# A change to a kernel

A Trainium2 kernel in Tile. Each change is traced through the code before it is run; then its result is given, and at the end why.

## The inputs

From the reference program:

~~~python
D_MODEL = 1024
BATCH = 1
SEQ = 256
DEPTH = 2
N_EVEN = (DEPTH + 1) // 2
N_ODD = DEPTH // 2
POOL_WINDOWS = (2, 4, 8, 16)
POOL_GROUPS = len(POOL_WINDOWS)
POOL_GROUP_DIM = D_MODEL // POOL_GROUPS
SSM_EXPAND = 2
SSM_D_INNER = SSM_EXPAND * D_MODEL
SSM_HEAD_DIM = 64
SSM_N_HEADS = SSM_D_INNER // SSM_HEAD_DIM
SSM_N_GROUPS = 8
SSM_HEADS_PER_GROUP = SSM_N_HEADS // SSM_N_GROUPS
SSM_D_STATE = 128
SSM_CONV = 4
SSM_CHUNK = 128
SSM_BC_DIM = SSM_N_GROUPS * SSM_D_STATE
SSM_CONV_DIM = SSM_D_INNER + 2 * SSM_BC_DIM
SSM_IN_DIM = SSM_D_INNER + SSM_CONV_DIM + SSM_N_HEADS
D_FF_DENSE = 2816
N_EXPERTS = 8
TOP_K = 2
D_FF_EXPERT = 3584
NORM_EPS = 1e-6
SSM_NORM_EPS = 1e-5
DT_MIN = 1e-3
DT_MAX = 1e-1
kernel_name = "hybrid_pool_ssd_moe_trunk"
_drawn_inputs = setup_inputs
def setup_inputs(seed: int = 0) -> dict:
    key = jax.random.key(seed)
    ks = jax.random.split(key, 32)
    f32 = jnp.float32
    def nrm(k, shape, fan_in):
        return jax.random.normal(k, shape, f32) * (fan_in ** -0.5)
    def gain(k, shape):
        return 1.0 + 0.1 * jax.random.normal(k, shape, f32)
    dt0 = jnp.exp(jax.random.uniform(ks[14], (N_ODD, SSM_N_HEADS), f32)
                  * (np.log(DT_MAX) - np.log(DT_MIN)) + np.log(DT_MIN))
    dt_bias = dt0 + jnp.log(-jnp.expm1(-dt0))
    return {
        "x": jax.random.normal(ks[0], (BATCH, SEQ, D_MODEL), f32),
        "pool_norm_w": gain(ks[1], (N_EVEN, D_MODEL)),
        "pool_w": nrm(ks[2], (N_EVEN, POOL_GROUPS, POOL_GROUP_DIM, POOL_GROUP_DIM), POOL_GROUP_DIM),
        "pool_scale": 0.5 + 0.05 * jax.random.normal(ks[3], (N_EVEN, D_MODEL), f32),
        "dense_norm_w": gain(ks[4], (N_EVEN, D_MODEL)),
        "dense_w_gate": nrm(ks[5], (N_EVEN, D_MODEL, D_FF_DENSE), D_MODEL),
        "dense_w_up": nrm(ks[6], (N_EVEN, D_MODEL, D_FF_DENSE), D_MODEL),
        "dense_w_down": nrm(ks[7], (N_EVEN, D_FF_DENSE, D_MODEL), D_FF_DENSE),
        "ssd_norm_w": gain(ks[8], (N_ODD, D_MODEL)),
        "ssd_w_in": nrm(ks[9], (N_ODD, D_MODEL, SSM_IN_DIM), D_MODEL),
        "ssd_conv_w": 0.5 * jax.random.normal(ks[10], (N_ODD, SSM_CONV, SSM_CONV_DIM), f32),
        "ssd_conv_b": 0.02 * jax.random.normal(ks[11], (N_ODD, SSM_CONV_DIM), f32),
        "ssd_dt_bias": dt_bias,
        "ssd_a_log": jnp.log(jax.random.uniform(ks[12], (N_ODD, SSM_N_HEADS), f32, 1.0, 16.0)),
        "ssd_d": gain(ks[13], (N_ODD, SSM_N_HEADS)),
        "ssd_gate_norm_w": gain(ks[15], (N_ODD, SSM_D_INNER)),
        "ssd_w_out": nrm(ks[16], (N_ODD, SSM_D_INNER, D_MODEL), SSM_D_INNER),
        "moe_norm_w": gain(ks[17], (N_ODD, D_MODEL)),
        "moe_w_router": nrm(ks[18], (N_ODD, D_MODEL, N_EXPERTS), D_MODEL),
        "moe_w_gate": nrm(ks[19], (N_ODD, N_EXPERTS, D_MODEL, D_FF_EXPERT), D_MODEL),
        "moe_w_up": nrm(ks[20], (N_ODD, N_EXPERTS, D_MODEL, D_FF_EXPERT), D_MODEL),
        "moe_w_down": nrm(ks[21], (N_ODD, N_EXPERTS, D_FF_EXPERT, D_MODEL), D_FF_EXPERT),
        "final_norm_w": gain(ks[22], (D_MODEL,)),
    }
def setup_inputs(seed=0):
    import zlib
    import numpy as np
    out = dict(_drawn_inputs(seed))
    spreads = {}
    factors = {}
    for name, (base, spread) in spreads.items():
        noise = np.random.default_rng([zlib.crc32(name.encode()), seed]).standard_normal(out[name].shape)
        drawn = base * np.exp(spread * noise) if base else spread * noise
        out[name] = __import__('jax').numpy.asarray(drawn.astype(out[name].dtype))
    for name, factor in factors.items():
        out[name] = (out[name] * factor).astype(out[name].dtype)
    return out
~~~

## The kernel

This version passes the check below. Parts that the changes do not touch are left out, as marked.

~~~python
from contextlib import ExitStack
import concourse.bass as bass
import concourse.tile as tile
from concourse import mybir
from concourse._compat import with_exitstack
F32 = mybir.dt.float32
F32R = mybir.dt.float32r
BF16 = mybir.dt.bfloat16
I32 = mybir.dt.int32
AF = mybir.ActivationFunctionType
ALU = mybir.AluOpType
AX = mybir.AxisListType
P = 128
D = 1024
T = 256
WINDOWS = (2, 4, 8, 16)
NFD = 11
NPAIR = 4
NE = 8
NFB = 7
NEG = -1e30
C_PN, C_GN, C_CB, C_CW, C_DTB, C_AL, C_MN, C_RT = 0, 8, 24, 56, 184, 185, 186, 194
C_ID = 258
C_IOTA, C_INV, C_TRI8 = C_ID + 128, C_ID + 256, C_ID + 260
NCOL = C_ID + 324
B_ID, B_NEG, B_TRI, B_ONE, B_SEL = 0, 128, 256, 384, 512
NBF = 544
NU = 17
NQ = 9
NQA = 15
NU2 = 5
NHT = 2
HALF = P // 2
NWARM = 12
NWARM2 = 3
class Stream:
    def __init__(self, nc, unit, chunks):
        self.nc, self.chunks = nc, chunks
        self.pools, self.of, self.cur, self.total, self.clock = [], {}, [], 0, 0
        self.add_pool(unit, NU)
        self.nd = self.ns = self.nu = 0
        self.raw, self.parts = {}, {}
        self.used = self.live = self.reserve = 0
        self.look, self.hold = 2, 1
    def add_pool(self, pool, n):
        self.pools.append((pool, [0] * n))
        self.total += n
    def get(self, shape, dt=F32):
        self.used += 1
        assert self.used <= self.total, "units"
        pool, times = min((p for p in self.pools if p[1]), key=lambda p: p[1][0])
        times.pop(0)
        t = pool.tile(shape, dt, tag="u", name="u")
        self.of[id(t)] = (t, times)
        return t
    def put(self, *tiles):
        for t in tiles:
            self.clock += 1
            self.of.pop(id(t))[1].append(self.clock)
            self.used -= 1
    def pump(self, to=1 << 30):
        while self.nd < min(len(self.chunks), to):
            if self.total - self.used <= max(0, self.look + self.hold - self.live) + 1 + self.reserve:
                break
            src, scale = self.chunks[self.nd]
            t = self.get([P, src.shape[-1]])
            self.nc.sync.dma_start(t, src)
            self.raw[self.nd] = t
            self.nd += 1
    def ahead(self, to):
        while self.ns < min(to, len(self.chunks)):
            i = self.ns
            src, scale = self.chunks[i]
            n = src.shape[-1]
            if i not in self.raw:
                self.pump(i + 1)
            raw = self.raw.pop(i)
            hi, lo = self.get([P, n], F32R), self.get([P, n], F32R)
            if i == 0:
# ... lines 80 to 84 left out
                self.rest = lambda: (self.nc.vector.tensor_sub(lo[:, D:], raw[:, D:], hi.bitcast(F32)[:, D:]),
                                     self.put(raw))
            elif scale is None:
                self.nc.scalar.activation(hi, raw, AF.Copy)
                self.nc.vector.tensor_sub(lo, raw, hi.bitcast(F32))
            else:
                for p, s in enumerate(range(0, n, D)):
                    c, w = slice(s, s + D), scale[p]
                    self.nc.scalar.activation(hi[:, c], raw[:, c], AF.Copy, scale=w)
# ... lines 94 to 101 left out
    def next(self, k, look=None):
        self.ahead(self.nu + 1 + (self.look if look is None else look))
        hi, lo = self.parts.pop(self.nu)
        self.cur.append((hi, lo))
        self.nu += 1
        return (hi.rearrange("p (k f) -> p k f", k=k), lo.rearrange("p (k f) -> p k f", k=k))
    def done(self, n=1):
        for _ in range(n):
            self.put(*self.cur.pop(0))
        self.live -= n
        self.pump()
@with_exitstack
def trunk_kernel(ctx, tc, x, cols, bands, cbf, rows, dskip, poolw, dgate, dup, ddown, wdt, wxbc, wz, wout,
                 mgate, mup, mdown, out, stop=None):
    nc = tc.nc
    cst = ctx.enter_context(tc.tile_pool(name="cst", bufs=1))
    unit = ctx.enter_context(tc.tile_pool(name="unit", bufs=NU))
    qp = ctx.enter_context(tc.tile_pool(name="qp", bufs=NQ))
    sm = ctx.enter_context(tc.tile_pool(name="sm", bufs=1))
    psA = ctx.enter_context(tc.tile_pool(name="psA", bufs=4, space=bass.MemoryType.PSUM))
    psB = ctx.enter_context(tc.tile_pool(name="psB", bufs=4, space=bass.MemoryType.PSUM))
    ctx.enter_context(tc.manual_schedule())
    mm, act, dve, pool = nc.tensor.matmul, nc.scalar.activation, nc.vector, nc.gpsimd
    def pa(shape=(P, 512), dt=F32):
        return psA.tile(list(shape), dt, tag="a", name="a")
    one_tag = []
    def pb(shape=(P, 512), dt=F32):
        if one_tag:
            return pa(shape, dt)
        return psB.tile(list(shape), dt, tag="b", name="b")
    def q(shape=(P, 512), dt=F32):
        return qp.tile(list(shape), dt, tag="q", name="q")
    small_n = [0]
    def small(shape, dt=F32, bufs=1):
        small_n[0] += 1
        return sm.tile(list(shape), dt, name=f"s{small_n[0]}")
    xs = cst.tile([P, 2, D], F32, name="xs")
    col = cst.tile([P, NCOL], F32, name="col")
    cb = cst.tile([P, NBF], BF16, name="cb")
    rowp = ctx.enter_context(tc.tile_pool(name="rowp", bufs=1))
    def row(i, eng=None, pool=None):
        t = (pool or rowp).tile([P, D], F32, tag="row", name="row")
        (eng or nc.scalar).dma_start(t, bass.AP(tensor=rows.tensor, offset=rows.offset + i * D,
                                                ap=[[0, P], [1, D]]))
        return t
    core_scope = ctx.enter_context(ExitStack())
    padp = core_scope.enter_context(tc.tile_pool(name="padp", bufs=1))
    qap = core_scope.enter_context(tc.tile_pool(name="qap", bufs=NQA))
    def qa(shape=(P, 512), dt=F32):
        return qap.tile(list(shape), dt, tag="qa", name="qa")
    xv = x.rearrange("(t p) d -> p t d", p=P)
    for t in range(2):
        nc.sync.dma_start(xs[:, t], xv[:, t])
    dsk = cst.tile([P, 32], F32, name="dsk")
    chunks = [(poolw, None)]
# ... lines 157 to 162 left out
    for j in range(NPAIR):
        bc, xx = [wxbc[8 + j], wxbc[12 + j]], [wxbc[2 * j], wxbc[2 * j + 1]]
        order += [wz[0], wz[1], wdt] + bc + xx if j == 0 else [wz[2 * j]] + bc + [wz[2 * j + 1]] + xx
    chunks += [(a, None) for a in order]
    for o in range(8):
        chunks.append((wout[o], [col[:, C_GN + 2 * o + e:C_GN + 2 * o + e + 1] for e in range(2)]))
    nbs = NE * NFB
    def gu(src, b):
        return [(src[b // NFB, b % NFB, h], None) for h in range(2)]
# ... lines 172 to 179 left out
    st = Stream(nc, unit, chunks)
    U, free = st.get, st.put
    ident = col[:, C_ID:C_ID + P]
    iota1 = col[:, C_IOTA:C_IOTA + P]
    eps6 = cst.tile([P, 1], F32, name="eps6")
    eps5 = cst.tile([P, 1], F32, name="eps5")
    dve.memset(eps6, 1e-6)
    dve.memset(eps5, 1e-5)
    def table(f):
        act(small([P, 1]), eps6, f)
    def mean_square(src, junk, parts, h, on_act=True):
        c = slice(h * 512, (h + 1) * 512)
        if on_act:
            act(junk[:, c], src[:, c], AF.Square, accum_out=parts[:, h:h + 1])
        else:
            dve.scalar_tensor_tensor(junk[:, c], src[:, c], 1.0, src[:, c], op0=ALU.mult, op1=ALU.mult,
                                     accum_out=parts[:, h:h + 1])
    def rstd(parts):
        s1, rs = small([P, 1]), small([P, 1])
        dve.tensor_add(s1, parts[:, 0:1], parts[:, 1:2])
        act(s1, s1, AF.Sqrt, scale=1.0 / D, bias=eps6)
        dve.reciprocal(rs, s1)
        return rs
    def hilo(hi, lo, src):
        act(hi, src, AF.Copy)
        dve.tensor_sub(lo, src, hi.bitcast(F32))
    def norm(t, w, junk, add):
        parts = small([P, 2])
        for h in range(2):
            add(t, h)
            mean_square(xs[:, t], junk, parts, h)
        rs = rstd(parts)
        for h in range(2):
            c = slice(h * 512, (h + 1) * 512)
            dve.scalar_tensor_tensor(junk[:, c], xs[:, t, c], rs, w[:, c], op0=ALU.mult, op1=ALU.mult)
    def norm_T(t, junk, th, tl):
        for kk in range(2):
            ps = pb((P, 4, P))
            for k in range(4):
                nc.tensor.transpose(ps[:, k], junk[:, (4 * kk + k) * P:(4 * kk + k + 1) * P], ident)
            d = (slice(None), slice(4 * kk, 4 * kk + 4), slice(t * P, (t + 1) * P))
            hilo(th[d], tl[d], ps)
    def wst(ps, wh, wl, f, xh, xl, ks):
        n = len(ks)
        c = slice(f * P, (f + 1) * P)
        for i, k in enumerate(ks):
            mm(ps, wh[:, k, c], xh[:, k], start=i == 0, stop=False)
            mm(ps, wh[:, k, c], xl[:, k], start=False, stop=False)
        for i, k in enumerate(ks):
            mm(ps, wl[:, k, c], xh[:, k], start=False, stop=i == n - 1)
    between = []
    def rows_mm(acc, tiles, start, stop, by_half=False):
        n = len(tiles)
        ops = []
        for i, (lh, ll, wh, wl) in enumerate(tiles):
            ops += [(lh, wh, start and i == 0, False), (ll, wh, False, False)]
        for i, (lh, ll, wh, wl) in enumerate(tiles):
            ops.append((lh, wl, False, stop and i == n - 1))
        for hs in ((0,), (1,)) if by_half else ((0, 1),):
            for a, w, first, last in ops:
                for h in hs:
                    mm(acc[h], a, w[:, h * 512:(h + 1) * 512], start=first, stop=last)
                    if between:
                        between.pop(0)()
    def finish(src):
        for t in range(2):
            nc.sync.dma_start(out.rearrange("(t p) d -> p t d", p=P)[:, t], src[:, t])
    st.look = 4
# ... lines 248 to 263 left out
    pool.memset(warm, 0.0)
    wps = pa()
    for i in range(NWARM):
        mm(wps, warm[:, :P], warm[:, 512:], start=True, stop=True)
    parts2 = [small([P, 2]), small([P, 2])]
    sums, rs2 = [small([P, 1]) for t in range(2)], [small([P, 1]) for t in range(2)]
    def half(t, h):
        c = slice(h * 512, (h + 1) * 512)
        act(hh[:, t, c], xs[:, t, c], AF.Copy, scale=rs2[t])
        return lambda: dve.scalar_tensor_tensor(hl[:, t, c], xs[:, t, c], rs2[t], hh.bitcast(F32)[:, t, c],
                                                op0=ALU.mult, op1=ALU.subtract)
    def root(t):
        dve.tensor_add(sums[t], parts2[t][:, 0:1], parts2[t][:, 1:2])
        act(sums[t], sums[t], AF.Sqrt, scale=1.0 / D, bias=eps6)
    pool.tensor_copy(band[:, :, :144], bandb[:, :, :144])
    pool.tensor_copy(band[:, :, 256:384], bandb[:, :, 144:])
    for h in range(2):
        mean_square(xs[:, 0], xn[:, 0], parts2[0], h, h == 0)
    root(0)
    dve.reciprocal(rs2[0], sums[0])
    lows = [half(0, 0), half(0, 1)]
    mean_square(xs[:, 1], xn[:, 1], parts2[1], 0, False)
    lows[0]()
    mean_square(xs[:, 1], xn[:, 1], parts2[1], 1)
    root(1)
    lows[1]()
# ... lines 290 to 293 left out
    st.ahead(1)
    pps = [[pa((P, T)), pb((P, T))] for g in range(4)]
    for t in range(2):
        for g in range(4):
            for c in range(2):
                ch = slice((2 * g + c) * P, (2 * g + c + 1) * P)
                o = pps[g][c][:, t * P:]
                b = band[:, g, 256:384] if t else band[:, g, :256]
                mm(o, hh[:, t, ch], b, start=t == 0, stop=False)
                mm(o, hl[:, t, ch], b, start=False, stop=t == 1)
# ... lines 304 to 311 left out
    st.rest()
    free(bandu, band, hh, hl)
    pwh, pwl = st.next(8, 0)
    th, tl = U([P, 8, T], F32R), U([P, 8, T], F32R)
    acc = [[pa(), pa()] for t in range(2)]
    for i in range(NWARM2):
        mm(acc[0][0], warm[:, :P], warm[:, 512:], start=True, stop=True)
    def pool_y(t):
        for g in range(4):
            o = acc[t][g // 2][:, (g % 2) * 256:(g % 2) * 256 + 256]
            ph, pl = pTs[g]
            for c in range(2):
                l = slice(t * P, (t + 1) * P)
                mm(o, ph[:, c, l], pwh[:, 2 * g + c], start=c == 0, stop=False)
                mm(o, ph[:, c, l], pwl[:, 2 * g + c], start=False, stop=False)
                mm(o, pl[:, c, l], pwh[:, 2 * g + c], start=False, stop=c == 1)
    def add_pool(t, h):
        s = slice(h * 512, (h + 1) * 512)
        y = qa()
        if t:
            dve.tensor_mul(y, acc[t][h], w_scale[:, s])
        else:
            for i in range(2):
                g = slice(i * 256, i * 256 + 256)
                dve.scalar_tensor_tensor(y[:, g], acc[t][h][:, g], col[:, C_INV + 2 * h + i:C_INV + 2 * h + i + 1],
                                         w_scale[:, h * 512 + i * 256:h * 512 + i * 256 + 256],
                                         op0=ALU.mult, op1=ALU.mult)
        dve.tensor_add(xs[:, t, s], xs[:, t, s], y)
    def add_acc(t, h):
        s = slice(h * 512, (h + 1) * 512)
        dve.tensor_add(xs[:, t, s], xs[:, t, s], acc[t][h])
    if stop == "pool":
        for t in range(2):
            pool_y(t)
            for h in range(2):
                add_pool(t, h)
        return finish(xs)
    pool_y(0)
    norm(0, w_dense, xn[:, 0], add_pool)
# ... lines 351 to 354 left out
    def first_block(t):
        l = slice(t * P, (t + 1) * P)
        ps = pb((P, 2, 256))
        for i, (wh, wl) in enumerate(first):
            for k in range(8):
                a, b = th[:, k, l], tl[:, k, l]
                mm(ps[:, i], a, wh[:, k], start=k == 0, stop=False)
                mm(ps[:, i], a, wl[:, k], start=False, stop=False)
                mm(ps[:, i], b, wh[:, k], start=False, stop=k == 7)
        return ps
    def first_act(ps):
        sil = q((P, 256))
        act(sil, ps[:, 0], AF.Silu)
        dve.tensor_mul(sil, sil, ps[:, 1])
        return sil
# ... lines 370 to 379 left out
    st.done(2)
    acc = [[pa(), pa()] for t in range(2)]
    def down(f, parts, w=None, ts=(0, 1)):
        dh, dl = w or st.next(2)
        for t in ts:
            l = slice(t * P, (t + 1) * P)
            rows_mm(acc[t], [(parts[0][:, c, l], parts[1][:, c, l], dh[:, c], dl[:, c]) for c in range(2)],
                    f == 0, f == NFD - 1, f == NFD - 1)
        if w is None:
            st.done()
    parts = []
    st.look = 2
    for f in range(NFD):
        if f == NFD - 4:
            st.reserve = 5
        if f == NFD - 2:
            st.reserve, st.look = 4, 3
        hh, hl = q((P, 2, T), F32R), q((P, 2, T), F32R)
        if f:
            gps = pb((P, 2, T))
            wh, wl = st.next(8)
            for c in range(2):
# ... lines 402 to 404 left out
            act(sil, gps, AF.Silu)
            ups = pb((P, 2, T))
            wh, wl = st.next(8)
            for c in range(2):
                wst(ups[:, c], wh, wl, c, th, tl, range(8))
            st.done()
            if f == 1:
                ps = pb((P, 2, T))
                for t in range(2):
                    for c in range(2):
# ... lines 415 to 419 left out
        if 1 <= f < NFD - 1:
            down(f - 1, parts[f - 1])
    free(th, tl)
    table(AF.Sqrt)
    thz, tlz = U([P, 8, T], F32R), U([P, 8, T], F32R)
    st.reserve = 2
    last = [st.next(2, 2), st.next(2, 1)]
    for i in range(2):
        down(NFD - 2 + i, parts[NFD - 2 + i], last[i], (0,))
    if stop == "dense":
        for i in range(2):
            down(NFD - 2 + i, parts[NFD - 2 + i], last[i], (1,))
        for t in range(2):
            for h in range(2):
                add_acc(t, h)
        return finish(xs)
    norm(0, w_ssd, xn[:, 0], add_acc)
    down(NFD - 2, parts[NFD - 2], last[0], (1,))
# ... lines 438 to 441 left out
    norm(1, w_ssd, xn[:, 1], add_acc)
    st.reserve, st.look = 2, 2
    th, tl = thz, tlz
    nega = cst.tile([P, 1], F32, name="nega")
    nc.scalar.dma_start(dsk, bass.AP(tensor=dskip.tensor, offset=dskip.offset, ap=[[0, P], [1, 32]]))
    acs3 = padp.tile([96, T], BF16, name="acs3")
    tmaj = padp.tile([P, 2, P], F32, name="tmaj")
    def dt_part():
        wh, wl = st.next(8)
        dps = pb((P, T))
        wst(dps, wh, wl, 0, th, tl, range(8))
        st.done()
# ... lines 454 to 461 left out
        kc = small([P, 8])
        for i, k in enumerate(odd):
            pool.memset(kc[:, i:i + 1], 1.0 / k)
        pool.tensor_scalar(r, e, 2.0, None, op0=ALU.add)
# ... lines 466 to 502 left out
        yield
        ps = pa((P, 2, P))
        for c in range(2):
            nc.tensor.transpose(ps[:, c], stk[:, c * P:(c + 1) * P], ident)
        act(tmaj, ps, AF.Copy)
        yield
    def hb(what, c, j):
        o = what * 32 + 8 * j
        return tmaj[:, c, o:o + 8, None].to_broadcast([P, 8, 64])
    pads = [padp.tile([P, 2, T + 4], F32, name=f"pad{i}") for i in range(2)]
# ... lines 513 to 515 left out
    def xbc_chunk(ct0):
        wh, wl = st.next(8)
        ps = pb((P, 2, T))
        for c in range(2):
            wst(ps[:, c], wh, wl, c, th, tl, range(8))
# ... lines 521 to 534 left out
    def z_tile(zps, t, i, wh, wl):
        l = slice(t * P, (t + 1) * P)
        for k in range(4):
            mm(zps[t], th[:, 4 * i + k, l], wh[:, k], start=i == 0 and k == 0, stop=False)
            mm(zps[t], tl[:, 4 * i + k, l], wh[:, k], start=False, stop=False)
        for k in range(4):
            mm(zps[t], th[:, 4 * i + k, l], wl[:, k], start=False, stop=i == 1 and k == 3)
    def z_chunk(zps, i):
        wh, wl = st.next(4)
        for t in range(2):
            z_tile(zps, t, i, wh, wl)
        st.done()
    yT = {}
    ssq = cst.tile([P, 2, NPAIR], F32, name="ssq")
    def core(j, B, C, X, sz):
        bps = pa((P, 2, P))
        for i in range(2):
            nc.tensor.transpose(bps[:, i], B[:, i, 0:P], ident)
# ... lines 553 to 555 left out
        def x_tokens(c):
            ps = pa((P, 2, 2, P))
            for i in range(2):
                for s in range(2):
                    nc.tensor.transpose(ps[:, i, s], X[i][:, s, c * P:(c + 1) * P], ident)
            xt.append(qa((P, 8, 64)))
            act(xt[c].rearrange("p h d -> p (h d)"), ps.rearrange("p i s d -> p (i s d)"), AF.Copy)
        x_tokens(0)
        yield
        x_tokens(1)
        cbp = pa((P, 2, 2, P))
        for i in range(2):
            for c in range(2):
# ... lines 569 to 579 left out
        W = {}
        for c in range(2):
            for i in range(2):
                g = 2 * j + i
                ps = pa((P, 4, P))
                mm(ps, cb[:, B_ID:B_ID + P], cb[:, None, B_NEG:B_NEG + P].to_broadcast([P, 4, P]),
                   start=True, stop=False)
# ... lines 587 to 595 left out
            yield
        sps = pa((P, 2, 256))
        for i in range(2):
            mm(sps[:, i], bt[:, i], xde[:, 4 * i:4 * i + 4].rearrange("p h d -> p (h d)"), start=True, stop=True)
        S = qa((P, 2, 256))
        act(S, sps, AF.Copy)
        def diag(c):
            yps = pa((P, 8, 64))
            for h in range(8):
                mm(yps[:, h], W[h // 4, c][:, h % 4], xdt[c][:, h], start=True, stop=True)
            return yps
        def gated(c, eng):
            yf = xd[c].rearrange("p h d -> p (h d)")
            eng.tensor_mul(yf, yf, sz[c])
            return lambda: act(sz[c], yf, AF.Square, accum_out=ssq[:, c, j:j + 1])
# ... lines 611 to 613 left out
        yield
        ops = pa((P, 8, 64))
        for i in range(2):
            mm(ops[:, 4 * i:4 * i + 4].rearrange("p h d -> p (h d)"), C[:, i, P:], S[:, i], start=True, stop=True)
        yo = qa((P, 8, 64))
        dve.tensor_mul(yo, ops, hb(3, 1, j))
        pool.tensor_add(xd[1], xd[1], yo)
        square()
# ... lines 622 to 626 left out
        if j % 2 == 0:
            yT[j // 2] = (U([P, 8, T], F32R), U([P, 8, T], F32R))
        yh, yl = yT[j // 2]
        for t in range(2):
            ps = pa((P, 4, P))
            for k in range(4):
                nc.tensor.transpose(ps[:, k], xd[t].rearrange("p h d -> p (h d)")[:, k * P:(k + 1) * P], ident)
            d = (slice(None), slice(4 * (j % 2), 4 * (j % 2) + 4), slice(t * P, (t + 1) * P))
            hilo(yh[d], yl[d], ps)
        square()
    cores = {}
    def step(*js):
        for j in js:
            if j in cores:
                next(cores[j], None)
    for j in range(NPAIR):
        zps = [pb(), pb()]
        if j == 0:
            zw = [st.next(4, 1), st.next(4, 0)]
            for i in range(2):
                z_tile(zps, 0, i, *zw[i])
            norm_T(1, xn[:, 1], th, tl)
            free(xn)
            w_moe = row(3)
            for i in range(2):
# ... lines 652 to 654 left out
            next(dtg)
        else:
            z_chunk(zps, 0)
            if j == 1:
                next(dtg)
            step(j - 2)
        B = xbc_chunk(16 + 2 * j)
# ... lines 662 to 664 left out
        C = xbc_chunk(24 + 2 * j)
# ... lines 666 to 676 left out
        X = []
# ... lines 678 to 683 left out
        cores[j] = core(j, B, C, X, sz)
    free(th, tl)
    rtw = col[:, C_RT:C_RT + 64].rearrange("p (k e) -> p k e", k=8)
    pool.tensor_mul(rtw, rtw, col[:, C_MN:C_MN + 8, None].to_broadcast([P, 8, 8]))
    lg = small([P, 2, 8])
    def add_out(t, h):
        s = slice(h * 512, (h + 1) * 512)
        dve.scalar_tensor_tensor(xs[:, t, s], acc[t][h], rgr[:, t:t + 1], xs[:, t, s], op0=ALU.mult, op1=ALU.add)
    def route_x(t, h):
        s = slice(h * 512, (h + 1) * 512)
        xw = q()
        pool.tensor_mul(xw, xs[:, t, s], w_moe[:, s])
        act(hnh[:, t, s], xw, AF.Copy)
        return lambda eng: eng.tensor_sub(hnl[:, t, s], xw, hnh.bitcast(F32)[:, t, s])
    def route_T(t):
        xT = [q((P, 4, P)), q((P, 4, P))]
        for kk in range(2):
            ps = pa((P, 4, P))
            for k in range(4):
                nc.tensor.transpose(ps[:, k], xs[:, t, (4 * kk + k) * P:(4 * kk + k + 1) * P], ident)
            (act(xT[kk], ps, AF.Copy) if kk else dve.tensor_copy(xT[kk], ps))
        return xT
    def route_l(t, xT):
        lps = pa((P, 8))
        def part(k):
            return lambda: mm(lps, xT[k // 4][:, k % 4], rtw[:, k], start=k == 0, stop=k == 7)
        return lps, [part(k) for k in range(8)]
    def out_proj(o, w=None, ts=(0, 1), by_half=False):
        wh, wl = w or st.next(2)
        yh, yl = yT[o // 4]
        k = [(2 * o + e) % 8 for e in range(2)]
        for t in ts:
            l = slice(t * P, (t + 1) * P)
            rows_mm(acc[t], [(yh[:, k[e], l], yl[:, k[e], l], wh[:, e], wl[:, e]) for e in range(2)],
                    o == 0, o == 7, by_half)
        if w is None:
            st.done()
    tri8 = col[:, C_TRI8:C_TRI8 + 64].rearrange("p (a e) -> p a e", a=8)
# ... lines 722 to 724 left out
    def choose(t):
        other = lg[:, t, None, :].to_broadcast([P, 8, 8])
        own = lg[:, t, :, None].to_broadcast([P, 8, 8])
        dve.tensor_tensor(cgt[:, t], other, own, op=ALU.is_gt)
        dve.tensor_tensor(ceq[:, t], other, own, op=ALU.is_equal)
        dve.tensor_mul(ceq[:, t], ceq[:, t], tri8)
        dve.tensor_add(cgt[:, t], cgt[:, t], ceq[:, t])
        dve.tensor_reduce(rank[:, t], cgt[:, t], axis=AX.X, op=ALU.add)
        dve.tensor_scalar(selb[:, t], rank[:, t], 1.5, None, op0=ALU.is_lt)
    st.reserve, st.look = 2, 2
    acc = [[pb(), pb()] for t in range(2)]
    for o in range(6):
        out_proj(o)
        step(*([NPAIR - 2, NPAIR - 1] if o < 2 else [NPAIR - 1]))
        if o == 3:
            free(*yT[0])
    step(NPAIR - 1)
    core_scope.close()
    unit2 = ctx.enter_context(tc.tile_pool(name="unit2", bufs=NU2))
    htp = ctx.enter_context(tc.tile_pool(name="htp", bufs=NHT))
    st.add_pool(unit2, NU2)
    def U2(shape, dt=F32):
        return unit2.tile(shape, dt, tag="u", name="u")
# ... lines 748 to 752 left out
    last = [st.next(2, 2), st.next(2, 1)]
    hnh, hnl = U([P, 2, D], F32R), U([P, 2, D], F32R)
    for i in range(2):
        out_proj(6 + i, last[i], (0,))
    sq2 = [small([P, 2]) for t in range(2)]
    junk = [q(), q()]
    for h in range(2):
        add_out(0, h)
        act(junk[0], xs[:, 0, h * 512:(h + 1) * 512], AF.Square, accum_out=sq2[0][:, h:h + 1])
    rs2 = [rstd(sq2[0])]
    out_proj(6, last[0], (1,))
# ... lines 764 to 770 left out
    for h in range(2):
        add_out(1, h)
        act(junk[1], xs[:, 1, h * 512:(h + 1) * 512], AF.Square, accum_out=sq2[1][:, h:h + 1])
    free(*yT[1])
    st.hold = 2
    st.done(2)
    if stop == "ssd":
        return finish(xs)
    xT = route_T(1)
    lps1, parts = route_l(1, xT)
    for p in parts:
        p()
    for low in [route_x(1, h) for h in range(2)]:
        low(pool)
    wps = pb()
    def keep_warm(n):
        for i in range(n):
            mm(wps, cb[:, B_ID:B_ID + P], cb[:, :512], start=True, stop=True)
# ... lines 789 to 793 left out
    table(AF.Exp)
    pps = pb((P, 2, 8))
    tri, ones = cb[:, B_TRI:B_TRI + P], cb[:, B_ONE:B_ONE + P]
    mm(pps[:, 0], tri, selb[:, 0], start=True, stop=True)
    mm(pps[:, 1], ones, selb[:, 0], start=True, stop=False)
    mm(pps[:, 1], tri, selb[:, 1], start=False, stop=True)
    cps = pb((P, 8))
    mm(cps, ones, selb[:, 0], start=True, stop=False)
    mm(cps, ones, selb[:, 1], start=False, stop=True)
    pos1 = cst.tile([P, 2, 8], F32, name="pos1")
    dve.tensor_mul(pos1, pps, sel)
    nh, pos_o, pos_e = small([P, 8]), cst.tile([P, 2, 8], F32, name="pos_o"), cst.tile([P, 2, 8], F32, name="pos_e")
# ... lines 806 to 809 left out
    few = cst.tile([P, 8], F32, name="few")
    dve.tensor_scalar(few, cps, HALF + 0.5, None, op0=ALU.is_lt)
    many = cst.tile([P, 8], I32, name="many")
    dve.tensor_scalar(many, cps, HALF + 0.5, None, op0=ALU.is_gt)
    shift = cst.tile([P, P], F32R, name="shift")
    pool.memset(shift.bitcast(F32)[:, HALF:], 0.0)
    pool.tensor_copy(shift[:, :HALF], ident[:, HALF:])
    comb = cst.tile([P, 2, 8, 2], F32, name="comb")
    flag = cst.tile([P, 1], I32, name="flag")
# ... lines 819 to 832 left out
        dve.tensor_scalar(flag, cmx, 128.5, None, op0=ALU.is_gt)
    w_fin = row(4)
    class Pair:
        pass
    def gather(e0, pos, alloc=U):
        pr = Pair()
        pr.D = q((P, 2, 2, P), F32R)
        Dp = pr.D.rearrange("p t e (s a) -> p t e s a", a=2)
        for a in range(2):
            dve.tensor_tensor(Dp[:, :, :, :, a], iota1[:, None, None, :HALF].to_broadcast([P, 2, 2, HALF]),
                              pos[a][:, :, e0:e0 + 2, None].to_broadcast([P, 2, 2, HALF]), op=ALU.is_equal)
        pr.x = [alloc([P, 8, 2, P], F32R) for e in range(2)]
        Dv = pr.D.rearrange("p t e s -> p t (e s)")
        if e0 == 0 and pos[2] is pos1:
            keep_warm(3)
        yield pr
        for kk in range(4):
            ph, pl = pa((P, 2, T)), pb((P, 2, T))
            for src, ps in ((hnh, ph), (hnl, pl)):
                for k in range(2):
                    c = slice((2 * kk + k) * P, (2 * kk + k + 1) * P)
                    for t in range(2):
                        mm(ps[:, k], src[:, t, c], Dv[:, t], start=t == 0, stop=t == 1)
            for e in range(2):
                s = slice(e * P, (e + 1) * P)
                act(pr.x[e][:, 2 * kk:2 * kk + 2, 0], ph[:, :, s], AF.Copy)
            for e in range(2):
                s = slice(e * P, (e + 1) * P)
                dve.tensor_copy(pr.x[e][:, 2 * kk:2 * kk + 2, 1], pl[:, :, s])
            if kk == 0:
                plain = q((P, 2, 2, P))
                dve.tensor_tensor(plain, iota1[:, None, None, :].to_broadcast([P, 2, 2, P]),
                                  pos[2][:, :, e0:e0 + 2, None].to_broadcast([P, 2, 2, P]), op=ALU.is_equal)
            yield pr
        ps = pb((P, 2, 2))
        for e in range(2):
            for i, one_hot in enumerate((pr.D.bitcast(F32), plain)):
                for t in range(2):
                    mm(ps[:, e, i:i + 1], one_hot[:, t, e], comb[:, t, e0 + e, i:i + 1], start=t == 0, stop=t == 1)
        pr.g = small([P, 2, 2])
        dve.tensor_copy(pr.g, ps)
        yield pr
    def transposed_slots(pr, e, dt=None):
        ps = pb((P, 2, P))
        for t in range(2):
            nc.tensor.transpose(ps[:, t], pr.D.bitcast(F32)[:, t, e], ident)
        dt = dt or sm.tile([P, 2, P], F32R, tag="dt", name="dt", bufs=2)
        act(dt, ps, AF.Copy)
        return dt
    def scatter_part(dt, yh, yl, t, h):
        ps = pa() if h else pb()
        mm(ps, dt[:, t], yh[h], start=True, stop=False)
        mm(ps, dt[:, t], yl[h], start=False, stop=True)
        s = slice(h * 512, (h + 1) * 512)
        dve.tensor_add(xs[:, t, s], xs[:, t, s], ps)
    def scatter(dt, yh, yl):
        for t in range(2):
            for h in range(2):
                scatter_part(dt, yh, yl, t, h)
    def gate_out(acc, g, y=None):
        y = y or [q(dt=F32R) for _ in range(4)]
        yh, yl = y[:2], y[2:]
        for h in range(2):
            act(yh[h], acc[h], AF.Copy, scale=g)
            dve.scalar_tensor_tensor(yl[h], acc[h], g, yh[h].bitcast(F32), op0=ALU.mult, op1=ALU.subtract)
        return yh, yl
    todo = []
    def either(e, large, small):
        ready = todo[:]
        todo.clear()
        def products(ops):
            for o in ops:
                mm(*o[:3], start=o[3], stop=o[4], skip_group_check=True)
        def fold(m, low, ps):
            mm(ps, m, low, start=False, stop=True, skip_group_check=True)
        with tc.If(many_r[e] > 0) as branch:
            n = len(large) - 4
            products(large[:n])
            for f, m, low, ps, _ in ready:
                if f != e:
                    fold(m, low, ps)
            products(large[n:])
        with branch.Else():
            n = len(small) - 4
            products(small[:n])
            for f, m, low, ps, _ in ready:
                fold(m, low, ps)
            products(small[n:])
        for t in ready:
            t[-1]()
    shifts = {}
    def later(e, ps, then):
        low = q(dt=F32R)
        act(low, ps, AF.Copy)
        todo.append((e, shifts.get(e, shift), low, ps, then))
    def gmm(ps, b):
        e = b // NFB
        x = pair[e // 2].x[e % 2]
        large, small = [], []
        halves = [st.next(4) for i in range(1 if b == 1 else 2)]
        for i in range(2):
            if i == len(halves):
                either(e, large, small)
                large, small = [], []
                halves.append(st.next(4))
            wh, wl = halves[i]
            ends = [], []
            for k in range(4):
                kk, first, last = 4 * i + k, i == 0 and k == 0, i == 1 and k == 3
                both = x[:, kk].rearrange("p a s -> p (a s)")[:, ::2]
                large += [(ps, x[:, kk, 0], wh[:, k], first, False), (ps, x[:, kk, 1], wh[:, k], False, False)]
                ends[0].append((ps, x[:, kk, 0], wl[:, k], False, last))
                small.append((ps, both, wh[:, k], first, False))
                ends[1].append((ps, both, wl[:, k], False, last))
# ... lines 947 to 950 left out
    pair = {}
    pr = None
    gen = gather(0, (pos_e, pos_o, pos1))
    pair[0] = next(gen)
    combine()
    for _ in range(4):
        next(gen)
    many_r = []
    def load_flag():
        e = len(many_r)
        many_r.append(nc.values_load(many[0:1, e:e + 1], engines=(mybir.EngineType.PE,), min_val=0, max_val=1,
                                     skip_runtime_bounds_check_because="a comparison's result"))
    load_flag()
    st.ahead(st.nu + 2)
    def gate(b):
        ps, sil, e = pa(), q(), b // NFB
        gmm(ps, b)
        def then():
            act(sil, ps, AF.Silu, scale=pair[e // 2].g[:, e % 2, 1:2])
            if b == nbs - 1:
                table(AF.Sqrt)
        later(e, ps, then)
        return sil
    def up(b, sil):
        ps, e = pa(), b // NFB
        gmm(ps, b)
        later(e, ps, lambda: dve.scalar_tensor_tensor(sil, ps, pair[e // 2].g[:, e % 2, 1:2], sil,
                                                      op0=ALU.mult, op1=ALU.mult))
        return sil
    def Tr(h):
        ps = pb((P, 4, P))
        for k in range(4):
            nc.tensor.transpose(ps[:, k], h[:, k * P:(k + 1) * P], ident)
        hx = htp.tile([P, 4, P, 2], F32R, tag="ht", name="ht")
        hilo(hx[:, :, :, 0], hx[:, :, :, 1], ps)
        return hx
    def down_part(b, acc, hx, tiles):
        first, last = b % NFB == 0, b % NFB == NFB - 1
        large, small = [], []
        for ks, (dh, dl) in zip(tiles, [st.next(len(ks)) for ks in tiles]):
            ends = [], []
            for i, k in enumerate(ks):
                both = hx[:, k].rearrange("p s a -> p (s a)")[:, :P]
                for h in range(2):
                    c = slice(h * 512, (h + 1) * 512)
                    s, z = first and k == 0, last and k == 3
                    large.append((acc[h], hx[:, k, :, 0], dh[:, i, c], s, False))
                    small.append((acc[h], both, dh[:, i, c], s, False))
                    ends[0].append((acc[h], hx[:, k, :, 0], dl[:, i, c], False, z))
                    ends[1].append((acc[h], both, dl[:, i, c], False, z))
                for h in range(2):
                    large.append((acc[h], hx[:, k, :, 1], dh[:, i, slice(h * 512, (h + 1) * 512)], False, False))
            large += ends[0]
            small += ends[1]
        if len(tiles) == 1 and len(tiles[0]) == 1:
            large.sort(key=lambda o: o[0] is acc[1])
            small.sort(key=lambda o: o[0] is acc[1])
        either(b // NFB, large, small)
        st.done(len(tiles))
    both = ((0, 1), (2, 3))
    st.reserve = 0
    sil = gate(0)
    next(gen)
    h = up(0, sil)
    pend = gen = acc = None
    for b in range(nbs - 3):
        e, fb = b // NFB, b % NFB
        if e % 2 == 0 and fb == NFB - 4 and e + 2 < NE:
            st.reserve = 2
        if fb == NFB - 2 and e + 1 < NE:
            shifts[e + 1] = q((P, P), F32R)
            act(shifts[e + 1], shift, AF.Copy, scale=few[:, e + 1:e + 2])
        if fb == 2 and e + 1 < NE:
            load_flag()
        if b == 4:
            more = nc.values_load(flag[0:1, 0:1], min_val=0, max_val=1,
                                  skip_runtime_bounds_check_because="a comparison's result")
        sil = gate(b + 1)
        hx = Tr(h)
        if pend is not None:
            scatter(*pend)
            pend = None
        if e % 2 == 1 and fb == 0 and e + 1 < NE:
            gen = gather(e + 1, (pos_e, pos_o, pos1))
            st.reserve = 0
        if gen is not None:
            pair[e // 2 + 1] = next(gen)
            if fb == NFB - 2:
                gen = None
        h = up(b + 1, sil)
        if (b + 1) % NFB == NFB - 1:
            free(pair[e // 2].x[e % 2])
        if fb == 0:
            acc = [pb(), pb()]
            shifts.clear()
        pr = pair[e // 2]
        if fb == NFB - 1:
            dt = transposed_slots(pr, e % 2)
        down_part(b, acc, hx, both)
        if fb == NFB - 1:
            pend = (dt,) + gate_out(acc, pr.g[:, e % 2, 0:1])
    hT = []
    sil = gate(nbs - 2)
    hT.append(Tr(h))
    h = up(nbs - 2, sil)
    sil = gate(nbs - 1)
    h2 = up(nbs - 1, sil)
    hT.append(Tr(h))
    free(pr.x[1])
    dt = transposed_slots(pr, 1)
    down_part(nbs - 3, acc, hT[0], both)
    down_part(nbs - 2, acc, hT[1], both[:1])
    hT.append(Tr(h2))
    down_part(nbs - 2, acc, hT[1], both[1:])
    down_part(nbs - 1, acc, hT[2], both[:1])
    for k in both[1]:
        down_part(nbs - 1, acc, hT[2], ((k,),))
    assert st.nu == len(chunks)
    one_tag.append(1)
    with tc.If(more > 0):
        pos2 = [small([P, 2, 8]) for a in range(3)]
        dve.tensor_scalar(pos2[2], pos1, -128.0, None, op0=ALU.add)
        dve.tensor_scalar(pos2[1], pos2[2], 0.5, None, op0=ALU.mult)
        dve.tensor_scalar(pos2[0], pos2[1], 0.5, None, op0=ALU.add)
        for e in range(NE):
            if e % 2 == 0:
                for pr2 in gather(e, pos2, U2):
                    pass
            acc2 = [pa(), pa()]
            for fb in range(NFB):
                pss = []
                for src in (mgate, mup):
                    ps = pa()
                    for i in range(2):
                        w = U2([P, 4, 512])
                        nc.sync.dma_start(w.rearrange("p k f -> p (k f)"), src[e, fb, i])
                        for k in range(4):
                            kk = 4 * i + k
                            mm(ps, pr2.x[e % 2].bitcast(F32)[:, kk, 0], w[:, k], start=kk == 0, stop=False)
                            mm(ps, pr2.x[e % 2].bitcast(F32)[:, kk, 1], w[:, k], start=False, stop=kk == 7)
                    pss.append(ps)
                h, g = q(), pr2.g[:, e % 2, 1:2]
                act(h, pss[0], AF.Silu, scale=g)
                dve.scalar_tensor_tensor(h, pss[1], g, h, op0=ALU.mult, op1=ALU.mult)
                ps = pb((P, 4, P))
                for k in range(4):
                    nc.tensor.transpose(ps[:, k], h[:, k * P:(k + 1) * P], ident)
                hT2 = q((P, 4, P))
                act(hT2, ps, AF.Copy)
                for i in range(2):
                    w = U2([P, 2, D])
                    nc.sync.dma_start(w.rearrange("p k f -> p (k f)"), mdown[e, fb, i])
                    for k in range(2):
                        kk = 2 * i + k
                        for hf in range(2):
                            mm(acc2[hf], hT2[:, kk], w[:, k, hf * 512:(hf + 1) * 512],
                               start=fb == 0 and kk == 0, stop=fb == NFB - 1 and kk == 3)
            dt2 = transposed_slots(pr2, e % 2, q((P, 2, P), F32R))
            scatter(dt2, *gate_out(acc2, pr2.g[:, e % 2, 0:1]))
    one_tag.clear()
    table(AF.Sqrt)
    y = [U([P, 2, 512], F32R) for h in range(2)]
    yh, yl = gate_out(acc, pr.g[:, 1, 0:1], [y[h][:, i] for i in range(2) for h in range(2)])
    ov = out.rearrange("(t p) d -> p t d", p=P)
    o = U([P, 2, D])
    jk = U([P, 2, D])
    sq = [small([P, 2]) for t in range(2)]
    def final(t, h):
        scatter_part(dt, yh, yl, t, h)
        mean_square(xs[:, t], jk[:, t], sq[t], h)
        if t:
            s = slice(h * 512, (h + 1) * 512)
            pool.tensor_mul(o[:, 1, s], xs[:, 1, s], w_fin[:, s])
    sums, rs = [small([P, 1]) for t in range(2)], [small([P, 1]) for t in range(2)]
    def root(t):
        dve.tensor_add(sums[t], sq[t][:, 0:1], sq[t][:, 1:2])
        act(sums[t], sums[t], AF.Sqrt, scale=1.0 / D, bias=eps6)
    final(0, 0)
    final(0, 1)
    final(1, 0)
    root(0)
    final(1, 1)
    dve.reciprocal(rs[0], sums[0])
    for h in range(2):
        s = slice(h * 512, (h + 1) * 512)
        dve.scalar_tensor_tensor(o[:, 0, s], xs[:, 0, s], rs[0], w_fin[:, s], op0=ALU.mult, op1=ALU.mult)
        nc.sync.dma_start(ov[:, 0, s], o[:, 0, s])
        if h == 0:
            root(1)
            dve.reciprocal(rs[1], sums[1])
    for h in range(2):
        s = slice(h * 512, (h + 1) * 512)
        act(o[:, 1, s], o[:, 1, s], AF.Copy, scale=rs[1])
        nc.sync.dma_start(ov[:, 1, s], o[:, 1, s])
def _columns(v, n):
    return v.reshape(n, P).T
def layout(np, inputs):
    f32 = np.float32
    a = {k: np.asarray(v) for k, v in inputs.items()}
    r = {}
    r["x"] = a["x"].reshape(T, D)
    inv = np.ones((P, 4), f32)
    band = np.zeros((P, 4, 272), f32)
    tt = np.arange(P)[:, None]
    for g, w in enumerate(WINDOWS):
        to = np.arange(T)[None, :]
        cnt = np.minimum(to + 1, w)
        full = (to >= w - 1)
        m = ((tt <= to) & (tt > to - w)).astype(f32) - np.where(tt == to, cnt, 0)
        band[:, g, :144] = np.where(full, m / w, m)[:, :144]
        m = ((tt <= tt.T) & (tt > tt.T - w)).astype(f32) - np.where(tt == tt.T, w, 0)
        band[:, g, 144:] = m / w
        for i in range(w - 1):
            inv[i, g] = f32(1.0) / f32(i + 1)
# ... lines 1165 to 1168 left out
    r["cols"] = np.concatenate([
# ... lines 1170 to 1174 left out
        ident, iota1, inv, tri8], axis=1)
    bf = mybir.dt.np(BF16) if hasattr(mybir.dt, "np") else None
    if bf is None:
        import ml_dtypes
        bf = ml_dtypes.bfloat16
# ... lines 1180 to 1188 left out
    def kf(w, n):
        return w.reshape(8, P, n, 256).transpose(2, 1, 0, 3).reshape(n, P, 2048)
    def kd(w, n):
        return w.reshape(n, 2, P, D).transpose(0, 2, 1, 3).reshape(n, P, 2048)
# ... lines 1193 to 1201 left out
    for k, n in (("mgate", "moe_w_gate"), ("mup", "moe_w_up")):
        r[k] = a[n].reshape(NE, 2, 4, P, NFB, 512).transpose(0, 4, 1, 3, 2, 5).reshape(NE, NFB, 2, P, 2048)
    r["mdown"] = a["moe_w_down"].reshape(NE, NFB, 2, 2, P, D).transpose(0, 1, 2, 4, 3, 5).reshape(NE, NFB, 2, P, 2048)
    return r
_INS = ["x", "cols", "bands", "cbf", "rows", "dskip", "poolw", "dgate", "dup", "ddown", "wdt", "wxbc", "wz", "wout",
        "mgate", "mup", "mdown"]
def kernel(**inputs):
# ... lines 1209 to 1214 left out
    for name in _INS:
        v = np.ascontiguousarray(arrays[name])
        feed[f"in_{name}"] = v
        args.append(nc.dram_tensor(f"in_{name}", v.shape, mybir.dt.from_np(v.dtype), kind="ExternalInput").ap())
    args.append(nc.dram_tensor("out_0", (T, D), F32, kind="ExternalOutput").ap())
# ... lines 1220 to 1224 left out
~~~

## The check

Each version is built for the chip and then run in the instruction-level simulator with its race detector on. The run must end, and the outputs must be finite and agree with the reference within bounds. A version can fail by a data race, a semaphore race, a deadlock, NaN or inf, wrong values, a read of memory that it has not written, or a refusal by the build. The simulator fills memory that was never written with NaN and refuses most reads of bytes that still belong to an earlier tile. Tile gives a tile its slot at its first write; tiles of one tag take their slots in the order in which the code first writes them, while other ready work may be reordered; a deadlock over slots is found when the kernel is built.

## Change 1, to the kernel above

~~~diff
--- before.py
+++ after.py
@@ -885,10 +885,15 @@
         mm(ps, dt[:, t], yl[h], start=False, stop=True)
         s = slice(h * 512, (h + 1) * 512)
         dve.tensor_add(xs[:, t, s], xs[:, t, s], ps)
-    def scatter(dt, yh, yl):
+    def scatter(*ys):
         for t in range(2):
             for h in range(2):
-                scatter_part(dt, yh, yl, t, h)
+                ps = pa() if h else pb()
+                ops = [(dt[:, t], y[h]) for dt, yh, yl in ys for y in (yh, yl)]
+                for i, (d, y) in enumerate(ops):
+                    mm(ps, d, y, start=i == 0, stop=i == len(ops) - 1)
+                s = slice(h * 512, (h + 1) * 512)
+                dve.tensor_add(xs[:, t, s], xs[:, t, s], ps)
     def gate_out(acc, g, y=None):
         y = y or [q(dt=F32R) for _ in range(4)]
         yh, yl = y[:2], y[2:]
@@ -1012,11 +1017,11 @@
     sil = gate(0)
     next(gen)
     h = up(0, sil)
-    pend = gen = acc = None
+    pend, gen, acc, held = [], None, None, None
     for b in range(nbs - 3):
         e, fb = b // NFB, b % NFB
         if e % 2 == 0 and fb == NFB - 4 and e + 2 < NE:
-            st.reserve = 2
+            st.reserve = 3
         if fb == NFB - 2 and e + 1 < NE:
             shifts[e + 1] = q((P, P), F32R)
             act(shifts[e + 1], shift, AF.Copy, scale=few[:, e + 1:e + 2])
@@ -1027,9 +1032,12 @@
                                   skip_runtime_bounds_check_because="a comparison's result")
         sil = gate(b + 1)
         hx = Tr(h)
-        if pend is not None:
-            scatter(*pend)
-            pend = None
+        if len(pend) == 2 or pend and e + 2 >= NE:
+            scatter(*[(d,) + y for d, y in zip(dts, pend)])
+            pend = []
+            if held is not None:
+                free(held)
+                held = None
         if e % 2 == 1 and fb == 0 and e + 1 < NE:
             gen = gather(e + 1, (pos_e, pos_o, pos1))
             st.reserve = 0
@@ -1037,6 +1045,8 @@
             pair[e // 2 + 1] = next(gen)
             if fb == NFB - 2:
                 gen = None
+                if e + 3 == NE:
+                    free(hnh, hnl)
         h = up(b + 1, sil)
         if (b + 1) % NFB == NFB - 1:
             free(pair[e // 2].x[e % 2])
@@ -1045,10 +1055,14 @@
             shifts.clear()
         pr = pair[e // 2]
         if fb == NFB - 1:
-            dt = transposed_slots(pr, e % 2)
+            dts = [transposed_slots(pr, i) for i in ([0] if e + 2 == NE else [0, 1] if e % 2 else [])]
         down_part(b, acc, hx, both)
         if fb == NFB - 1:
-            pend = (dt,) + gate_out(acc, pr.g[:, e % 2, 0:1])
+            y = None
+            if e % 2 == 0 and e + 2 < NE:
+                held = U([P, 4, 512], F32R)
+                y = [held[:, i] for i in range(4)]
+            pend.append(gate_out(acc, pr.g[:, e % 2, 0:1], y))
     hT = []
     sil = gate(nbs - 2)
     hT.append(Tr(h))
@@ -1106,7 +1120,7 @@
                             mm(acc2[hf], hT2[:, kk], w[:, k, hf * 512:(hf + 1) * 512],
                                start=fb == 0 and kk == 0, stop=fb == NFB - 1 and kk == 3)
             dt2 = transposed_slots(pr2, e % 2, q((P, 2, P), F32R))
-            scatter(dt2, *gate_out(acc2, pr2.g[:, e % 2, 0:1]))
+            scatter((dt2,) + gate_out(acc2, pr2.g[:, e % 2, 0:1]))
     one_tag.clear()
     table(AF.Sqrt)
     y = [U([P, 2, 512], F32R) for h in range(2)]
~~~

### Trace

1. Hunks, in order.
 - `scatter(*ys)`: takes several (dt, yh, yl) triples and accumulates all in one PSUM group per (t, h). It touches `pa`/`pb` tiles and `xs`.
 - `pend, gen, acc, held`: `pend` becomes a list and `held` is a new name.
 - `st.reserve = 3`: unit bookkeeping at even e, fb 3.
 - Scatter condition: fires with two pending results, or one when `e + 2 >= NE`; afterwards it frees `held`.
 - `if e + 3 == NE: free(hnh, hnl)`: returns two units at e = 5, fb = 5.
 - `dts = [...]`: one or two `transposed_slots` tiles, tag "dt", bufs 2.
 - `held = U([P, 4, 512], F32R)`: a unit tile for e = 0, 2, 4, passed to `gate_out`.
 - Overflow branch: `scatter((dt2,) + gate_out(...))`.

2. Does the new scatter compute the right sum? `gate_out` returns `yh, yl`, a tuple of two lists. `(d,) + y` gives three items, and the comprehension unpacks `dt, yh, yl` and takes `y[h]`. For two experts there are four matmuls, with start on i = 0 and stop on i = 3. For one expert there are two, as in `scatter_part`. Each group has its own PSUM tile, so the Trainium skill's PSUM page on `first_mm` clearing a whole bank does no harm here. The overflow call passes one triple of three. Operands are SBUF F32R for TensorE, with PSUM read by VectorE, so they are legal. Closed by `stop=i == len(ops) - 1`.

3. Do `dts` and `pend` line up? The loop runs b = 0..52, and fb = 6 at b = 6, 13, 20, 27, 34, 41, 48, which is e = 0..6.
 - b = 6, e = 0: `dts = []`, `held` is taken, and `pend` has one item. At b = 7, e = 1: the length is 1 and 3 >= 8 is false, so there is no scatter.
 - b = 13, e = 1: `dts` has slots 0 and 1 of `pair[0]`, and `pend` has two. At b = 14 the scatter runs and `held` is freed.
 - b = 41, e = 5: two pending; scatter at b = 42, with `dts` from `pair[2]`.
 - b = 48, e = 6: `e + 2 == NE`, so `dts = [slot 0]`, and `y` stays None so q tiles are used. At b = 49, e = 7, the second clause fires with one item.
 Expert 7 is done after the loop with its own `dt`. Each expert is scattered once.

4. Are the "dt" and q slots enough? Two dt tiles are written at the end of an odd expert, read by the scatter in the next iteration, and next written an odd expert later (or at e = 6, after b = 42). Two buffers serve. `pr.D` was read last by the odd expert's `transposed_slots` before and still is, so its q tile lives no longer. The even expert's four q tiles are replaced by `held`, which lowers q pressure. The two transposes at an odd end each take a `pb` tile emptied by `act(dt, ps, AF.Copy)`; `acc` holds two of the four. No cycle there.

5. Is `held` written before it is read, and does it fit a unit? `[P, 4, 512]` is 2048 elements of 4 bytes, 8 KiB, the same as `[P, 2, D]`. `gate_out` writes `held[:, 0..1]` by `act` and `held[:, 2..3]` by VectorE before the scatter reads `y[h]`. All four are filled.

6. Does unit bookkeeping survive `held`? Total is NU + NU2 = 17 + 5 = 22. During e = 1 the long-lived units are `hnh`, `hnl`, `pair[0].x[1]`, two new x tiles and `held`: 6, leaving 16. The stream with look 2 and hold 2 needs about four split chunks, 8 units, plus one transient. `pump` breaks on `total - used <= max(0, look + hold - live) + 1 + reserve`, and reserve 3 is set at fb 3, before `held` at fb 6 and the two x tiles at the next fb 0. One plus two equals three, so the count works. The bookkeeping in the left-out part of `ahead` (the increment of `live`) is not needed for this.

7. Who reads `hnh` and `hnl` after the new `free`? Generator steps: fb 0 yields after allocating x, fb 1..4 run kk = 0..3, and fb 5 makes `pr.g`. So at e = 5, fb = 5 the gather for `pair[3]` has read both, and within the main loop nothing reads them again. However, after the loop stands `with tc.If(more > 0):` and in it `for pr2 in gather(e, pos2, U2)`. That generator runs `for src, ps in ((hnh, ph), (hnl, pl))` and `mm(ps[:, k], src[:, t, c], Dv[:, t], ...)`. The branch is traced into the program whatever `more` turns out to be at run time, so both tiles have accessors after `down_part(nbs - 1, ...)`.

8. What does `free` do to the tile itself? `put` only appends a time to the Stream's list and lowers `used`; it does not touch Tile. Tile gives back a slot once all accessors of the tile have finished, so `hnh` and `hnl` keep two real slots until the overflow branch. From b = 40 on, Stream believes in 22 units while only 20 real slots can turn over.

9. Are all 22 really demanded before the branch? At b = 40 there remain b = 41..52 and the tail, at about six chunks a step, some 80 chunks. Reserve is 0 from e = 5, fb 0 on and is not raised again, since `e + 2 < NE` fails at e = 6. `pump` keeps taking raw tiles until free units equal `max(0, 4 - live) + 1`. Then a split at live 3 starts from two free units and takes `hi` and `lo`, so `used` reaches 22. `get` takes the oldest freed entry of either pool, so the two entries from `hnh` and `hnl` are handed out among the following requests. Seventeen and five are the actual `bufs` of the pools, so no spare slot exists.

10. Follow the tile that gets such an entry. Its first write (a sync DMA into raw, or the `act` into `hi`) needs a slot of "u" held by `hnh` or `hnl`. That slot opens after the matmuls inside the `If`. Those come after the remaining `gmm` and `down_part` matmuls on TensorE, under `manual_schedule`, and these wait for weights from the very tile without a slot. The wait is circular. A weight chunk needed by experts 5 to 7 cannot be brought in until code after them has run.

11. Could this instead be an illegal read at run time? With 256 tokens and top 2 of 8, the overflow branch is probably not taken, so a stale read would not show in values. But the dependence is static: the slot is not given away while an accessor is still to come, so the build meets the cycle before any execution.

12. Forecast. The regrouped scatter, `dts`, `held` and reserve all hold. The fault is `free(hnh, hnl)` at e = 5 against the later `gather(e, pos2, U2)`, and it is certain on every schedule since the stream fills all 22 units. The expected first failure is a slot deadlock found at build.

Verdict before the run: it deadlocks (chance of passing: 6 in 100).

### Result

The version deadlocked.

~~~text
DeadlockException: Deadlock detected!
Tile u_12925 (needed by I-12927, InstTensorTensor from kernel.py::89) is waiting for a slot of tag 'u' (without tag= or offset=, a tile's tag is its name) of pool 'unit' (bufs=17); all of that tag's slots are held by u_11246, u_12584, u_12674, u_12676, u_12733, u_12735, u_12788, u_12790, u_12854, u_12856, u_12911, u_12913, u_12920, u_12921, u_12924, u_4251, u_4252.
If the tiles on a line above must be live at the same time, raise bufs= for their tag or give some of them another tag.
  line 1234, in kernel: with tile.TileContext(nc) as tc:
~~~

## Trying a fix

Steps 7 to 10 found it: in the list of 17 holders, `u_4251` and `u_4252`, numbered far below the rest, are likely `hnh` and `hnl`; `u_12925` is `lo`, written at line 89. Both units must stay counted, so the early `free(hnh, hnl)` goes.

~~~diff
--- before.py
+++ after.py
@@ -1046,6 +1046,4 @@
             if fb == NFB - 2:
                 gen = None
-                if e + 3 == NE:
-                    free(hnh, hnl)
         h = up(b + 1, sil)
         if (b + 1) % NFB == NFB - 1:
~~~

With both units counted, the stream can ask for at most 20 others while the overflow branch still needs the pair. The tightest stretch is an odd expert with `held`: six long-lived units leave 16 for about four split chunks, a transient and raw tiles. `held` is gone from b = 42 on, so the tail has the original demand. The residual risk is the left-out bookkeeping or a fault in the new scatter that the deadlock hid; neither looks likely. Chance of passing: 88 in 100.

The patched version passed the check.

The run confirms that the deadlock is gone and that `held` with `st.reserve = 3` fits in the check, though the patched version was not run on a chip. The patch cures the fault, with no order added. It gives up lending the stream two more units from e = 5 on; the grouped scatter stays. The forecast's "about four split chunks" rests on left-out lines of `ahead`. The kept hunks passed together; none was run alone.

## Why change 1 failed

The deciding rule comes from Tile: a slot stays held until the tile's last traced access, whatever Stream's `put` has recorded. A read under `with tc.If(more > 0):` counts, because the branch is traced for either value of `more`. What protected `hnh` and `hnl` before the change is that no line freed them, so Stream always counted their two slots as used.

On a chip. The build stops while the instructions are being ordered, so no program exists and nothing reaches a chip.

The trace in hindsight. The forecast was right, and by the real cause. Steps 7 to 10 decided it.

Step 10's "a sync DMA into raw, or the `act` into `hi`" misses the writer in the message: a tensor-tensor subtraction, into `lo`. Step 9's "some 80 chunks" is low: after the `free`, 91 `st.next` calls remain. Step 8's "only appends a time" leaves out `self.of.pop` and `self.clock += 1`; the conclusion stands.

Step 6 says that the increment of `live` is not needed, but the threshold of `pump` that it quotes subtracts `live`, so its count rests on left-out lines too. Step 9's `live` of 3 rests on left-out lines of `ahead`; step 11's "probably not taken" was a guess. Step 1's "one or two" tiles in `dts` leaves out e = 0, 2, 4, where the list is empty, as step 3 has it for e = 0.

The patched version keeps the grouped scatter, `dts`, `held` and `st.reserve = 3`, and together they pass this check. That agrees with what steps 2 to 6 concluded about them, without testing any one alone.

To carry over. When a change returns a tile early to a hand-kept slot counter, search all later traced code, conditional branches included, for an access to that tile. The counter may reissue the slot, but Tile holds it until the last such access, and the build deadlocks if that access has to come after work that needs the slot.
